# A change to a kernel

A Trainium2 kernel in raw Bass. Each change is traced through the code before it is run; then its result is given, and at the end why.

## The inputs

From the reference program:

~~~python
D_MODEL = 1024
BATCH = 1
SEQ = 128
DEPTH = 4
DEC_BATCH = 1
DEC_SEQ = 256
PAST_LEN = 128
GRID_W = 64
N_MIXERS = 3
N_LAYERS_DA = (DEPTH + 2) // 3
N_LAYERS_RWKV = (DEPTH + 1) // 3
N_LAYERS_SWA = DEPTH // 3
Q_BLOCK = 128
ROPE_BASE = 10000.0
NORM_EPS = 1e-6
D_FF = 4 * D_MODEL
NEG_INF = -1e30
DA_HEAD_DIM = 64
DA_HEADS = D_MODEL // (2 * DA_HEAD_DIM)
RWKV_HEAD = 64
RWKV_HEADS = D_MODEL // RWKV_HEAD
RWKV_DECAY_LORA = 64
RWKV_ICLR_LORA = 64
RWKV_GATE_LORA = 128
RWKV_GN_EPS = 64e-5
SWA_HEAD_DIM = 64
SWA_HEADS = D_MODEL // SWA_HEAD_DIM
SWA_KV_HEADS = SWA_HEADS // 4
SWA_GROUP = SWA_HEADS // SWA_KV_HEADS
WINDOW = 128
kernel_name = 'hybrid_diffusion_prefix_trunk_step'
f32 = jnp.float32
~~~

The reference program's inputs, by name, type and shape:

~~~text
x_prompt: float32 [1, 128, 1024]
x_sample: float32 [1, 256, 1024]
cache_da_k: float32 [1, 2, 128, 8, 128]
cache_da_v: float32 [1, 2, 128, 8, 128]
state_rwkv: float32 [1, 1, 2, 16, 64, 64]
cache_swa_k: float32 [1, 1, 128, 4, 64]
cache_swa_v: float32 [1, 1, 128, 4, 64]
c: float32 [1, 1024]
c_ctx: float32 [1024]
ada_w: float32 [4, 1024, 6144]
ada_b: float32 [4, 6144]
mlp_w1: float32 [4, 1024, 4096]
mlp_w2: float32 [4, 4096, 1024]
da_wqkv: float32 [2, 1024, 3072]
da_q_norm: float32 [2, 64]
da_k_norm: float32 [2, 64]
da_lambda: float32 [2, 4, 64]
da_subln: float32 [2, 128]
da_wo: float32 [2, 1024, 1024]
rwkv_mu: float32 [1, 6, 1024]
rwkv_wrkv: float32 [1, 3, 1024, 1024]
rwkv_w0: float32 [1, 2, 1024]
rwkv_w1: float32 [1, 2, 1024, 64]
rwkv_w2: float32 [1, 2, 64, 1024]
rwkv_a0: float32 [1, 2, 1024]
rwkv_a1: float32 [1, 2, 1024, 64]
rwkv_a2: float32 [1, 2, 64, 1024]
rwkv_g1: float32 [1, 1024, 128]
rwkv_g2: float32 [1, 128, 1024]
rwkv_k_k: float32 [1, 1024]
rwkv_k_a: float32 [1, 1024]
rwkv_r_k: float32 [1, 16, 64]
rwkv_ln_w: float32 [1, 1024]
rwkv_ln_b: float32 [1, 1024]
rwkv_wo: float32 [1, 1024, 1024]
swa_wqkv: float32 [1, 1024, 1536]
swa_q_norm: float32 [1, 64]
swa_k_norm: float32 [1, 64]
swa_sink: float32 [1, 16]
swa_wo: float32 [1, 1024, 1024]
~~~

## The kernel

This version passes the check below. Parts that the changes do not touch are left out, as marked.

~~~python
import math
from contextlib import ExitStack
import numpy as np
# ... lines 4 to 9 stand in the diff
P = 128
D = 1024
KT = D // P
CTX, LAT, PAST = 128, 256, 128
TOK = CTX + LAT
TT = TOK // P
DEPTH = 4
FF = 4 * D
FT = FF // P
HD = 64
GRID_W = 64
CH = 64
NCH = TOK // CH
LEVELS = 6
# ... lines 24 to 27 left out
SCALE = HD ** -0.5
GROUPS = ((0, slice(0, CTX)), (1, slice(CTX, TOK)))
SLAB = 256
SLOTS = 4
ADA_SLOTS = 3
ADA_UNITS = 6 * D // SLAB
CONST_COLS = {}
# ... lines 35 to 41 stand in the diff
def constants():
    c = np.zeros((P, CONST_N), np.float32)
# ... lines 44 to 66 left out
    first, levels, causal = np.zeros((P, 2, 64)), np.zeros((P, 2, LEVELS, 64)), np.zeros((P, 2, 2, 64))
    for z in range(2):
# ... lines 69 to 73 left out
        causal[:, z, 0] = row < col
        causal[:, z, 1] = row <= col
# ... lines 76 to 81 stand in the diff
    return c
def over(ap, n):
    return ap.unsqueeze(1).to_broadcast([ap.shape[0], n, ap.shape[1]])
def build(nc, I, O):
    ctx = ExitStack()
    with ctx:
        def sb(name, *shape):
            return ctx.enter_context(nc.sbuf_tensor(name, [P, *shape], F32))
        sems = {}
        def sem(name):
            if name not in sems:
                sems[name] = ctx.enter_context(nc.semaphore(name))
            return sems[name]
        const = sb("const", CONST_N)
        K = {n: const[:, s] for n, s in CONST_COLS.items()}
        band = K["band"].rearrange("p (b t) -> p b t", b=2)
        first = K["first"].rearrange("p (z t) -> p z t", z=2)
        levels = K["levels"].rearrange("p (z n t) -> p z n t", z=2, n=LEVELS)
        causal = K["causal"].rearrange("p (z t) -> p z t", z=2)
        xT = sb("xT", KT, TOK)
        hT = sb("hT", KT, TOK)
        slab = sb("slab", SLOTS, KT, SLAB)
        ada_slab = sb("ada_slab", ADA_SLOTS, KT, SLAB)
        mod = sb("mod", DEPTH, 48, 2)
        ada_b = sb("ada_b", DEPTH * 48)
        cond = sb("cond", KT, 2)
        rstd = sb("rstd", TOK)
# ... lines 109 to 123 stand in the diff
                self.at += n
                assert self.at <= self.of.shape[1], self.at
# ... lines 126 to 131 left out
        def base(name):
            return count.get(name, 0)
        def add(**kw):
            for k, v in kw.items():
                count[k] = count.get(k, 0) + v
        class Link:
            def __init__(self, eng, name, start=None):
                self.eng, self.name, self.sem, self.n = eng, name, sem(name), 0
                self.start = base(name) if start is None else start
            def __call__(self, ins):
                self.n += 1
                ins.then_inc(self.sem, 1)
                self.eng.wait_ge(self.sem, self.start + self.n)
            def close(self):
                add(**{self.name: self.n})
        def alone(eng):
            eng.wait_ge(sem("const_in"), 16)
        def start_at(eng, name, value):
            if not (isinstance(value, int) and value <= 0):
                eng.wait_ge(sem(name), value)
# ... lines 152 to 158 stand in the diff
            phases[name] = (len(run_after), len(runs), src)
            for r in runs:
                run_after.append((run_after[-1] if run_after else 0) + r)
        def cols(w, at):
            return w.rearrange("(k p) n -> p k n", p=P)[:, :, bass.ds(at, SLAB)]
        def load_unit(sp, name, u):
            start, _, src = phases[name]
            g = start + u
            if g >= SLOTS:
                sp.wait_ge(run_done, run_after[g - SLOTS])
            sp.dma_start(slab[:, g % SLOTS], src(u)).then_inc(slab_ready[g % SLOTS], 16)
# ... lines 170 to 173 left out
        def load_first(sp, following):
            if following:
                for u in range(min(SLOTS, phases[following][1])):
# ... lines 177 to 214 stand in the diff
                nc.scalar.activation(hT[:, k], xT[:, k], ACT.Square).then_inc(sem("sq_ready"), 1)
            act.wait_ge(sem("sum_done"), base("sum_done") + 1)
            nc.scalar.activation(rstd[:, :], bank(7, TOK), ACT.Sqrt, scale=1.0 / D, bias=K["eps"])\
                .then_inc(sem("std_ready"), 1)
            for k in range(KT):
                act.wait_ge(sem("xn_ready"), b + k + 1)
                for g, t in GROUPS:
                    ins = nc.scalar.activation(out(k, g), hT[:, k, t], ACT.Identity,
# ... lines 223 to 228 stand in the diff
                mm = nc.tensor.matmul(bank(7, TOK), K["ones"], hT[:, k], start=k == 0, stop=k == KT - 1)
            mm.then_inc(sem("sum_done"), 1)
        def norm_dve(dve, link):
            dve.wait_ge(sem("std_ready"), base("sum_done") + 1)
            link(nc.vector.reciprocal(rstd[:, :], rstd[:, :]))
            for k in range(KT):
                nc.vector.tensor_tensor(hT[:, k], xT[:, k], rstd[:, :], ALU.mult).then_inc(sem("xn_ready"), 1)
        def norm_counts():
            add(sq_ready=KT, sum_done=1)
        def in_place(k, g):
            return hT[:, k, GROUPS[g][1]]
        def has_h(pe, k):
            pe.wait_ge(sem("h_ready"), base("sq_ready") + k + 1)
        def flat(ap):
            return ap.rearrange("p a b -> p (a b)")
        def residual(layer, half, n, acc):
            for g, t in GROUPS:
                gate = flat(mod[:, layer, bass.ds(n + (3 * half + 2) * KT, 1), g:g + 1])
                x = flat(xT[:, bass.ds(n, 1), t])
                ins = nc.vector.scalar_tensor_tensor(x, acc[:, t], gate, x, ALU.mult, ALU.add)
# ... lines 249 to 260 stand in the diff
            ab = row(I["ada_b"].rearrange("l n -> (l n)"))
            loads = [(rows[0:96, 0], ab[0:96]), (rows[0:96, 1], ab[96:192])]
# ... lines 263 to 281 left out
            x_loads = [(xtok[:, 0], I["x_prompt"][0])] + [
                (xtok[:, 1 + t], I["x_sample"][0, t * P:(t + 1) * P]) for t in range(2)]
            with nc.Block() as block:
# ... lines 285 to 293 stand in the diff
                    for dst, s in loads:
                        act.dma_start(dst, s).then_inc(sem("rows_in"), 16)
                    for dst, s in x_loads:
                        act.dma_start(dst, s).then_inc(sem("x_in"), 16)
                    act.wait_ge(sem("rows_done"), 4)
                    nc.scalar.activation(sg[:, :], bank(3, 24)[:, 0:16], ACT.Sigmoid).then_inc(sem("sig_cond"), 1)
                    for j in range(2):
# ... lines 301 to 306 stand in the diff
                    pe.wait_ge(sem("rows_in"), 16 * len(loads))
                    for i, n in enumerate(n_rows):
                        nc.tensor.transpose(bank(i, n), rows[0:n, i], K["ident"][0:n, 0:n])\
                            .then_inc(sem("rows_done"), 1)
                    pe.wait_ge(sem("x_in"), 16 * TT)
                    for k in range(KT):
                        if k >= 2:
                            pe.wait_ge(sem("x_taken"), k - 1)
                        for t in range(TT):
# ... lines 316 to 327 stand in the diff
                    dve.wait_ge(sem("rows_done"), 4)
                    nc.vector.tensor_copy(ada_b[:, 0:96], bank(0, 96))
                    nc.vector.tensor_copy(ada_b[:, 96:192], bank(1, 96))
                    link(nc.vector.tensor_copy(vecs[:, :], bank(2, 120)))
                    dve.wait_ge(sem("sig_cond"), 1)
                    link(nc.vector.tensor_copy(small[:, :], bank(3, 24)[:, 16:24]))
                    nc.vector.tensor_tensor(cond[:, :, :].rearrange("p k g -> p g k"),
# ... lines 335 to 340 stand in the diff
                    for j in range(2):
                        s = small[:, 6 + j:7 + j]
                        link(nc.vector.tensor_scalar(s, s, 1.0 - lambda_init(3 * j), None, ALU.mult))
                    for j in range(2):
                        for m in range(2):
                            link(nc.vector.tensor_tensor(lam_in[:, j, 2 * m], lam_in[:, j, 2 * m],
                                                         lam_in[:, j, 2 * m + 1], ALU.mult))
                            nc.vector.tensor_reduce(lam[:, 4 * j + m:4 * j + m + 1], lam_in[:, j, 2 * m], AX_X,
                                                    ALU.add).then_inc(sem("lam_dots"), 1)
                        dve.wait_ge(sem("lam_exps"), j + 1)
# ... lines 351 to 467 stand in the diff
            start, n, _ = phases[name]
            for u in range(n):
                has_slab(pe, start + u)
                for j in range(2):
# ... lines 472 to 478 left out
                    mm.then_inc(run_done, 1)
        def wo_dve(dve, name, layer):
            runs = run_after[phases[name][0] - 1]
            for g in range(KT):
                dve.wait_ge(run_done, runs + g + 1)
                residual(layer, 0, g, bank(g % 2, TOK)).then_inc(acc_taken, 1)
# ... lines 485 to 525 left out
                                         bias=K["eps"]).then_inc(sem("head_std"), 1)
# ... lines 527 to 560 left out
        def turn_keys_pe(pe, kc, k, n, before):
# ... lines 562 to 564 left out
            pe.wait_ge(sem("head_std"), base("head_sq") + before)
# ... lines 566 to 570 left out
        def turn_keys_act(act, k, kout, n):
            b = base("keys_turned")
            for i in range(2):
                act.wait_ge(sem("keys_turned"), b + i + 1)
                for q in range(0, n, 4):
                    m = min(4, n - q)
                    src = bank((6, 2)[i] + q // 4, m, P)
                    dst = k[:, q:q + m, TOK:TOK + PAST] if i == 0 else \
                        kout[:, q * P:(q + m) * P].rearrange("p (c t) -> p c t", c=m)
                    ins = nc.scalar.activation(dst, src, ACT.Copy)
            ins.then_inc(sem("kout_ready"), 1)
        def da_phases(layer):
# ... lines 583 to 591 stand in the diff
            probs, pr, prT = c(2, 2, TOK), c(2, TOK), c(2, TOK)
            neg, total, inv = c(2, 4), c(2, 2), c(2, 2)
# ... lines 594 to 597 left out
            def dst(n):
# ... lines 599 to 602 left out
            with nc.Block() as block:
                @block.sync
                def _(sp):
                    load_phase(sp, name, f"wo{layer}")
                    sp.wait_ge(sem("kout_ready"), base("kout_ready") + 1)
                    sp.dma_start(O["new_da_k"][0, j].rearrange("t h d -> t (h d)"), kout).then_inc(sem("kv_stored"), 16)
                    sp.dma_start(O["new_da_v"][0, j].rearrange("t h d -> t (h d)"), v[:, 0])\
                        .then_inc(sem("kv_stored"), 16)
                @block.tensor
                def _(pe):
                    norm_pe(pe)
                    qk_pe(pe, start, n_tiles, dst, ws)
                    v_pe(pe, start, v_units, n_tiles)
                    turn_keys_pe(pe, kc, k, KT, n_tiles)
# ... lines 617 to 626 left out
                def _(dve):
                    link = Link(dve, "dve_step")
                    norm_dve(dve, link)
                    qk_dve(dve, link, n_tiles, dst, gain, ws)
                    link.close()
# ... lines 632 to 722 left out
            with nc.Block() as block:
                @block.sync
                def _(sp):
                    load_phase(sp, f"wo{layer}", following)
# ... lines 727 to 735 left out
                def _(act):
                    for h in range(KT):
                        nc.scalar.activation(hT[:, h], o[:, h], ACT.Square).then_inc(sem("o_sq"), 1)
                    for h in range(KT):
                        act.wait_ge(sem("o_sum"), sb_ + h + 1)
                        start_at(act, "o_norm", sb_ + h - 1)
                        nc.scalar.activation(ws["rinv"][:, h % 2], bank(2 + h % 2, TOK), ACT.Sqrt, scale=1.0 / P,
                                             bias=K["eps"]).then_inc(sem("o_std"), 1)
# ... lines 744 to 753 left out
            add(o_sq=KT, acc_taken=KT)
            stored["kv_stored"] = base("kv_stored")
# ... lines 756 to 763 stand in the diff
            kc, kout = c(KV), c(KV)
            probs, prT = c(2, 2, TOK), c(2, 2, TOK)
# ... lines 766 to 771 left out
            def dst(n):
# ... lines 773 to 776 left out
            with nc.Block() as block:
                @block.sync
                def _(sp):
                    load_phase(sp, name, f"wo{layer}")
                    sp.wait_ge(sem("kout_ready"), base("kout_ready") + 1)
# ... lines 782 to 925 left out
                def _(sp):
                    load_phase(sp, f"wo{layer}", following)
                @block.tensor
                def _(pe):
                    wo_pe(pe, f"wo{layer}", o, lambda k: None)
                @block.vector
                def _(dve):
                    wo_dve(dve, f"wo{layer}", layer)
# ... lines 934 to 940 left out
        def step_loads(sp, j, stage_in):
            if j == 0:
                sp.wait_ge(run_done, run_after[phases["wo1"][0] - 1])
# ... lines 944 to 947 left out
            for i, w in enumerate((I["rwkv_w2"][0].rearrange("z r d -> (z r) d"),
                                   I["rwkv_a2"][0].rearrange("z r d -> (z r) d"), I["rwkv_g2"][0])):
                sp.dma_start(slab[:, 3, i, 0:P], w[:, bass.ds(j * P, P)]).then_inc(sem("l_in"), 16)
# ... lines 951 to 954 left out
            for z in range(2):
                for hh in range(2):
                    r = slice(64 * hh, 64 * hh + 64)
                    sp.dma_start(stage_in[r, z, r], flat3(I["state_rwkv"][0, 0, z, bass.ds(j * 2 + hh, 1)]))\
# ... lines 959 to 966 stand in the diff
            shared = c.at
            PAD = TOK + 4
            hP, mixed, delta, w_mid = c(KT, PAD), c(2, 3, TOK), c(2, TOK), c(3, KT, P)
            PADS = (0, CTX + 2)
            with nc.Block() as block:
                @block.gpsimd
                def _(pool):
                    for at in (0, CTX + 1, CTX + 2, PAD - 1):
                        ins = nc.gpsimd.memset(hP[:, :, at:at + 1], 0.0)
                    ins.then_inc(sem("pads_zero"), 1)
                    nc.gpsimd.memset(stage_in, 0.0).then_inc(sem("stage_zero"), 1)
                    nc.gpsimd.memset(S, 0.0)
                @block.scalar
                def _(act):
# ... lines 981 to 988 left out
                    for i, f in enumerate((ACT.Tanh, ACT.Copy, ACT.Sigmoid)):
                        ins = nc.scalar.activation(mids[:, i], bank(2 + i, TOK), f)
# ... lines 991 to 997 left out
                        dve.wait_ge(sem("h_ready"), base("sq_ready") + k + 1)
# ... lines 999 to 1032 left out
                def _(sp):
                    step_loads(sp, 0, stage_in)
# ... lines 1035 to 1060 left out
                def __init__(self, eng, j):
                    self.eng, self.j, self.made = eng, j, {}
# ... lines 1063 to 1068 left out
                def link(self, name, ins):
                    self.inc(name, ins)
                    self.wait(name, self.made[name])
                def close(self):
                    for n, m in self.made.items():
                        assert m == PER[n], (n, m, PER[n])
# ... lines 1075 to 1085 left out
                def _(sp):
                    sp.wait_ge(sem("proj"), PER["proj"])
                    for j in range(1, KT):
                        step_loads(sp, j, stage_in)
                    sp.wait_ge(sem("proj"), KT * PER["proj"])
                    load_first(sp, f"wo{layer}")
# ... lines 1092 to 1375 left out
                        def link(ins):
                            st.link("dstep", ins)
# ... lines 1378 to 1462 left out
            with nc.Block() as block:
                @block.sync
                def _(sp):
                    load_phase(sp, f"wo{layer}", following)
                @block.tensor
                def _(pe):
                    wo_pe(pe, f"wo{layer}", hT, lambda k: None)
                @block.vector
# ... lines 1471 to 1478 stand in the diff
                def _(pe):
                    for t in range(TT):
# ... lines 1481 to 1489 left out
                def _(dve):
                    for n in range(2 * TT):
                        dve.wait_ge(sem("y_turned"), n + 1)
                        nc.vector.tensor_copy(ytok[:, n // 2, (n % 2) * 512:(n % 2 + 1) * 512], bank(n % 2, 512))\
                            .then_inc(sem("y_taken"), 1)
                @block.sync
                def _(sp):
                    for t in range(TT):
                        sp.wait_ge(sem("y_taken"), 2 * (t + 1))
                        dst = O["y_prompt"][0] if t == 0 else O["y_sample"][0, (t - 1) * P:t * P]
                        sp.dma_start(dst, ytok[:, t]).then_inc(sem("out"), 16)
                    sp.wait_ge(sem("out"), 16 * TT)
                    for n, v in stored.items():
                        sp.wait_ge(sem(n), v)
        stored = {}
# ... lines 1505 to 1516 stand in the diff
          "swa_q_norm swa_k_norm swa_sink swa_wo").split()
OUTPUTS = {"y_prompt": (1, CTX, D), "y_sample": (1, LAT, D), "new_da_k": (1, 2, CTX, 8, P), "new_da_v": (1, 2, CTX, 8, P),
           "new_state_rwkv": (1, 1, 2, 16, HD, HD), "new_swa_k": (1, 1, CTX, 4, HD), "new_swa_v": (1, 1, CTX, 4, HD)}
def kernel(**inputs):
# ... lines 1521 to 1525 left out
    I = {n[3:]: nc.dram_tensor(n, a.shape, mybir.dt.from_np(a.dtype), kind="ExternalInput").ap()
         for n, a in arrays.items()}
    O = {n: nc.dram_tensor(f"out_{n}", s, F32, kind="ExternalOutput").ap() for n, s in OUTPUTS.items()}
# ... lines 1529 to 1531 left out
~~~

## The check

Each version is built for the chip and then run in the instruction-level simulator with its race detector on. The run must end, and the outputs must be finite and agree with the reference within bounds. A version can fail by a data race, a semaphore race, a deadlock, NaN or inf, wrong values, a read of memory that it has not written, or a refusal by the build. The simulator fills memory that was never written with NaN and refuses most reads of bytes that still belong to an earlier tile. The race detector takes semaphore waits and drains, with what follows from them, as order. Queue order serves between TensorE's matmuls and transposes, except in the row-tile case below; on another engine it does not order a compute instruction's write after an earlier compute instruction's read, whatever the distance. It also counts as data races, when nothing orders them, two engines on one PSUM bank and 32-partition quadrant, reads included; two matmuls from different row tiles of one tiling mode into one bank and quadrant; and two Pool instructions in which different Q7 cores both read or both write the same 16 partitions, the cores being counted from each operand's start partition. A wait on an engine's compute instruction covers its earlier compute instructions. Most reads of SBUF or PSUM bytes last written under another tensor's name are refused, padding included.

## Change 1, to the kernel above

~~~diff
--- before.py
+++ after.py
@@ -4,6 +4,7 @@
 import concourse.bass as bass
 from concourse import mybir
 F32 = mybir.dt.float32
+F32R = mybir.dt.float32r
 ACT = mybir.ActivationFunctionType
 ALU = mybir.AluOpType
 AX_X = mybir.AxisListType.X
@@ -35,7 +36,7 @@
 _at = 0
 for _name, _n in (("ident", P), ("blocks", P), ("ones", P), ("swap32", P), ("swap64", P), ("cos", LAT), ("sin", LAT),
                   ("band", 2 * TOK), ("eye64", 64), ("first", 2 * 64), ("levels", 2 * LEVELS * 64),
-                  ("causal", 2 * 128), ("restart", TOK), ("eps", 1), ("gn_eps", 1)):
+                  ("causal", 2 * 128), ("add_parts", 12), ("restart", TOK), ("eps", 1), ("gn_eps", 1)):
     CONST_COLS[_name] = slice(_at, _at + _n)
     _at += _n
 CONST_N = _at
@@ -76,6 +77,7 @@
     c[:, CONST_COLS["first"]] = first.reshape(P, -1)
     c[:, CONST_COLS["levels"]] = levels.reshape(P, -1)
     c[:, CONST_COLS["causal"]] = causal.reshape(P, -1)
+    c[:, CONST_COLS["add_parts"]] = (p < 24) & (p // 4 == q[:, :12] // 2) & (p % 2 == q[:, :12] % 2)
     c[:, CONST_COLS["restart"]] = (np.arange(TOK) % CH != 0)[None, :]
     c[:, CONST_COLS["eps"]] = EPS
     c[:, CONST_COLS["gn_eps"]] = GN_EPS
@@ -109,15 +111,15 @@
         small = sb("small", 8)
         vecs = sb("vecs", 120)
         lam = sb("lam", 8)
-        arena = sb("arena", 27900)
+        ROOM = 27900
         psum = ctx.enter_context(nc.psum_tensor("psum", [P, 8, 512], F32))
         def bank(b, *shape):
             n = int(np.prod(shape))
             v = psum[:, b, 0:n]
             return v if len(shape) == 1 else v.rearrange("p (a b) -> p a b", a=shape[0])
         class Carve:
-            def __init__(self, of=None):
-                self.at, self.of = 0, arena[:, :] if of is None else of
+            def __init__(self, of):
+                self.at, self.of = 0, of
             def __call__(self, *shape):
                 n = int(np.prod(shape))
                 v = self.of[:, self.at:self.at + n]
@@ -152,7 +154,7 @@
                 if not isinstance(value, int):
                     alone(eng)
         slab_ready = [sem(f"slab_ready{s}") for s in range(SLOTS)]
-        run_done, acc_taken = sem("run_done"), sem("acc_taken")
+        run_done, acc_taken, split_ready = sem("run_done"), sem("acc_taken"), sem("split_ready")
         run_after = []
         phases = {}
         def phase(name, runs, src):
@@ -177,38 +179,50 @@
                     load_unit(sp, following, u)
         def has_slab(pe, u, it=0):
             pe.wait_ge(slab_ready[u % SLOTS], 16 * (u // SLOTS + 1) + it * 16)
-        ADA_STEPS = ADA_UNITS // ADA_SLOTS
-        def ada_load(sp, layer, it):
-            for s in range(ADA_SLOTS):
-                a = layer * ADA_STEPS + it
-                start_at(sp, "ada_used", (a - 1) * ADA_SLOTS + (s + 1))
-                sp.dma_start(ada_slab[:, s], cols(I["ada_w"][layer], (it * ADA_SLOTS + s) * SLAB))\
-                    .then_inc(sem(f"ada_ready{s}"), 16)
-        def ada_products(pe, layer, it, s):
-            a = layer * ADA_STEPS + it
-            pe.wait_ge(sem(f"ada_ready{s}"), (a + 1) * 16)
-            if s == 0:
-                start_at(pe, "mod_step", a)
-            for j in range(2):
-                at = 2 * (2 * s + j)
-                for k in range(KT):
-                    mm = nc.tensor.matmul(psum[:, 6, at:at + 2], ada_slab[:, s, k, j * P:(j + 1) * P], cond[:, k, :],
-                                          start=k == 0, stop=k == KT - 1)
-            mm.then_inc(sem("ada_used"), 1)
+        ADA_GROUP = 6
+        ADA_GROUPS = ADA_UNITS // ADA_GROUP
+        PAD4 = 4 * (ADA_GROUP - 1)
+        CONDW = 2 * PAD4 + 4
+        def window(cw, k, s):
+            return cw[:, k, PAD4 - 4 * s:PAD4 - 4 * s + 4 * ADA_GROUP]
+        def ada_load(sp, layer, it, s):
+            start_at(sp, "ada_free", layer * ADA_UNITS + s + 1 - ADA_SLOTS + it * ADA_GROUP)
+            sp.dma_start(ada_slab[:, s % ADA_SLOTS], cols(I["ada_w"][layer], (it * ADA_GROUP + s) * SLAB))\
+                .then_inc(sem(f"ada_ready{s % ADA_SLOTS}"), 16)
+        def ada_ready(eng, layer, it, s):
+            loads = (layer * ADA_UNITS + s) // ADA_SLOTS + 1
+            eng.wait_ge(sem(f"ada_ready{s % ADA_SLOTS}"), loads * 16 + it * (16 * ADA_GROUP // ADA_SLOTS))
+        def ada_rows(act, layer, it, done, first, rows):
+            act.wait_ge(sem(done), first + it * ADA_GROUP)
+            nc.scalar.activation(rows[0:4 * ADA_GROUP, :], psum[0:4 * ADA_GROUP, 6, 0:SLAB], ACT.Copy)\
+                .then_inc(sem("rows_ready"), 1)
+        def bank6_cols(h):
+            at = SLAB + 2 * ADA_GROUP * h
+            return psum[:, 6, at:at + 2 * ADA_GROUP]
+        def ada_turn(pe, layer, it, rows):
+            g = layer * ADA_GROUPS + it
+            pe.wait_ge(sem("rows_ready"), g + 1)
+            start_at(pe, "mod_step", g)
+            for h in range(2):
+                mm = nc.tensor.matmul(bank6_cols(h), rows[0:4 * ADA_GROUP, h * P:(h + 1) * P],
+                                      K["add_parts"][0:4 * ADA_GROUP], start=True, stop=True)
+            mm.then_inc(sem("rows_turned"), 1)
         def ada_take(dve, layer, it):
-            a = layer * ADA_STEPS + it
-            dve.wait_ge(sem("ada_used"), (a + 1) * ADA_SLOTS)
-            n = 2 * ADA_SLOTS
-            nc.vector.tensor_tensor(
-                mod[:, layer, bass.ds(it * n, n), :], bank(6, n, 2),
-                ada_b[:, bass.ds(it * n + layer * 48, n)].unsqueeze(2).to_broadcast([P, n, 2]),
-                ALU.add).then_inc(sem("mod_step"), 1)
+            g = layer * ADA_GROUPS + it
+            dve.wait_ge(sem("rows_turned"), g + 1)
+            n = 2 * ADA_GROUP
+            dst = mod[:, layer, bass.ds(it * n, n), :].rearrange("p (s h) g -> p h s g", h=2)
+            b = ada_b[:, bass.ds(it * n + layer * 48, n)].rearrange("p (s h) -> p h s", h=2)
+            for h in range(2):
+                ins = nc.vector.tensor_tensor(dst[:, h], bank6_cols(h).rearrange("p (s g) -> p s g", g=2),
+                                              b[:, h].unsqueeze(2).to_broadcast([P, ADA_GROUP, 2]), ALU.add)
+            ins.then_inc(sem("mod_step"), 1)
         def ada_scale(dve, layer):
-            dve.wait_ge(sem("mod_step"), (layer + 1) * ADA_STEPS)
+            dve.wait_ge(sem("mod_step"), (layer + 1) * ADA_GROUPS)
             for c in (1, 4):
                 m = mod[:, layer, c * KT:(c + 1) * KT, :]
                 nc.vector.tensor_scalar(m, m, 1.0, None, ALU.add).then_inc(sem("mod_ready"), 1)
-        def norm_act(act, layer, half, out):
+        def norm_act(act, layer, half, out, upper=None):
             b = base("sq_ready")
             act.wait_ge(sem("mod_ready"), 2 * (layer + 1))
             for k in range(KT):
@@ -223,6 +237,12 @@
                                                scale=mod[:, layer, (3 * half + 1) * KT + k, g:g + 1],
                                                bias=mod[:, layer, 3 * half * KT + k, g:g + 1])
                 ins.then_inc(sem("h_ready"), 1)
+                if upper is not None and k >= 1:
+                    act.wait_ge(sem("h_ready"), b + k)
+                    nc.scalar.activation(upper[:, 0, k - 1], hT[:, k - 1], ACT.Copy).then_inc(sem("h_hi"), 1)
+            if upper is not None:
+                act.wait_ge(sem("h_ready"), b + KT)
+                nc.scalar.activation(upper[:, 0, KT - 1], hT[:, KT - 1], ACT.Copy).then_inc(sem("h_hi"), 1)
         def norm_pe(pe):
             for k in range(KT):
                 pe.wait_ge(sem("sq_ready"), base("sq_ready") + k + 1)
@@ -249,12 +269,13 @@
             return ins
         def lambda_init(i):
             return 0.8 - 0.6 * math.exp(-0.3 * i)
-        def setup(following):
-            carve = Carve()
+        def setup(following, room):
+            carve = Carve(room)
             xtok = carve(TT, D)
             rows = carve(4, P)
             lam_in = carve(2, 4, HD)
             sg = carve(16)
+            cond_pad, mod_rows = carve(KT, CONDW), carve(SLAB)
             n_rows = (96, 96, 120, 24)
             def row(v):
                 return v.rearrange("(r p) -> r p", p=P)
@@ -285,9 +306,11 @@
                 @block.sync
                 def _(sp):
                     sp.dma_start(const[:, :], I["consts"]).then_inc(sem("const_in"), 16)
-                    ada_load(sp, 0, 0)
-                    with sp.Fori(1, ADA_STEPS) as it:
-                        ada_load(sp, 0, it)
+                    for s in range(ADA_GROUP):
+                        ada_load(sp, 0, 0, s)
+                    with sp.Fori(1, ADA_GROUPS) as it:
+                        for s in range(ADA_GROUP):
+                            ada_load(sp, 0, it, s)
                     load_first(sp, following)
                 @block.scalar
                 def _(act):
@@ -301,6 +324,12 @@
                         act.wait_ge(sem("lam_dots"), 2 * (j + 1))
                         nc.scalar.activation(lam[:, 4 * j:4 * j + 2], lam[:, 4 * j:4 * j + 2], ACT.Exp)\
                             .then_inc(sem("lam_exps"), 1)
+                    with act.Fori(0, ADA_GROUPS) as it:
+                        ada_rows(act, 0, it, "ada_free", ADA_GROUP, mod_rows)
+                @block.gpsimd
+                def _(pool):
+                    nc.gpsimd.memset(mod_rows, 0.0).then_inc(sem("ada_mult"), 1)
+                    nc.gpsimd.memset(cond_pad, 0.0).then_inc(sem("pad_zero"), 1)
                 @block.tensor
                 def _(pe):
                     pe.wait_ge(sem("const_in"), 16)
@@ -316,12 +345,19 @@
                             mm = nc.tensor.transpose(bank(4 + k % 2, TT, P)[:, t], xtok[:, t, k * P:(k + 1) * P],
                                                      K["ident"])
                         mm.then_inc(sem("x_turned"), 1)
-                    pe.wait_ge(sem("cond_ready"), 1)
-                    for s in range(ADA_SLOTS):
-                        ada_products(pe, 0, 0, s)
-                    with pe.Fori(1, ADA_STEPS) as it:
-                        for s in range(ADA_SLOTS):
-                            ada_products(pe, 0, it, s)
+                    pe.wait_ge(sem("cond_ready"), 2)
+                    def group(it):
+                        for s in range(ADA_GROUP):
+                            ada_ready(pe, 0, it, s)
+                            for k in range(KT):
+                                mm = nc.tensor.matmul(psum[0:4 * ADA_GROUP, 6, 0:SLAB], window(cond_pad, k, s),
+                                                      ada_slab[:, s % ADA_SLOTS, k], start=s == 0 and k == 0,
+                                                      stop=s == ADA_GROUP - 1 and k == KT - 1)
+                            mm.then_inc(sem("ada_free"), 1)
+                        ada_turn(pe, 0, it, mod_rows)
+                    group(0)
+                    with pe.Fori(1, ADA_GROUPS) as it:
+                        group(it)
                 @block.vector
                 def _(dve):
                     link = Link(dve, "dve_step")
@@ -335,6 +371,9 @@
                                             bank(3, 24)[:, 0:16].rearrange("p (g k) -> p g k", g=2),
                                             sg.rearrange("p (g k) -> p g k", g=2), ALU.mult)\
                         .then_inc(sem("cond_ready"), 1)
+                    dve.wait_ge(sem("cond_ready"), 1)
+                    dve.wait_ge(sem("pad_zero"), 1)
+                    nc.vector.tensor_copy(cond_pad[:, :, PAD4:PAD4 + 2], cond[:, :, :]).then_inc(sem("cond_ready"), 1)
                     for k in range(KT):
                         dve.wait_ge(sem("x_turned"), k + 1)
                         nc.vector.tensor_copy(xT[:, k], bank(4 + k % 2, TOK)).then_inc(sem("x_taken"), 1)
@@ -351,117 +390,189 @@
                         link(nc.vector.tensor_scalar(lam[:, 4 * j + 2:4 * j + 3], lam[:, 4 * j:4 * j + 1],
                                                      lam[:, 4 * j + 1:4 * j + 2], lambda_init(3 * j),
                                                      ALU.subtract, ALU.add))
-                    ada_take(dve, 0, 0)
-                    with dve.Fori(1, ADA_STEPS) as it:
+                    with dve.Fori(0, ADA_GROUPS) as it:
                         ada_take(dve, 0, it)
                     ada_scale(dve, 0)
                     link.close()
-        UP_STEPS, DOWN_STEPS = FF // SLAB // SLOTS, D // SLAB
+        QUARTERS, UNITS = 4, 2 * SLOTS
         def mlp_phases(layer):
-            w2 = I["mlp_w2"][layer].rearrange("(g k p) n -> g p k n", g=SLOTS, p=P)
-            phase(f"up{layer}", [2] * (FF // SLAB), lambda u: cols(I["mlp_w1"][layer], u * SLAB))
-            phase(f"down{layer}", [2] * (SLOTS * DOWN_STEPS),
-                  lambda u: w2[u % SLOTS, :, :, (u // SLOTS) * SLAB:(u // SLOTS + 1) * SLAB])
+            def src(u):
+                q, r = divmod(u, UNITS)
+                return mlp_slab(layer, q, r)
+            phase(f"mlp{layer}", [2] * (QUARTERS * UNITS), src)
+        def mlp_slab(layer, q, r):
+            if r < SLOTS:
+                return cols(I["mlp_w1"][layer], (q * SLOTS + r) * SLAB)
+            w2 = I["mlp_w2"][layer].rearrange("(k p) n -> p k n", p=P)
+            return w2[:, bass.ds(q * KT, KT), (r - SLOTS) * SLAB:(r - SLOTS + 1) * SLAB]
         def mlp(layer, following):
-            carve = Carve()
-            hid = carve(FT, TOK)
             more = layer + 1 < DEPTH
-            up, down = phases[f"up{layer}"][0], phases[f"down{layer}"][0]
-            w2 = I["mlp_w2"][layer].rearrange("(g k p) n -> g p k n", g=SLOTS, p=P)
-            runs = run_after[up - 1]
-            runs_down = run_after[down - 1]
-            taken, hid_base = base("acc_taken"), base("hid_ready")
-            def tile(n):
-                return flat(hid[:, bass.ds(n, 1), :])
-            with nc.Block() as block:
-                @block.sync
-                def _(sp):
-                    if more:
-                        ada_load(sp, layer + 1, 0)
-                    with sp.Fori(1, UP_STEPS) as i:
-                        for s in range(SLOTS):
-                            sp.wait_ge(run_done, runs + (i - 1) * 2 * SLOTS + 2 * (s + 1))
-                            alone(sp)
-                            sp.dma_start(slab[:, (up + s) % SLOTS], cols(I["mlp_w1"][layer], (i * SLOTS + s) * SLAB))\
-                                .then_inc(slab_ready[(up + s) % SLOTS], 16)
+            L = layer + 1
+            start = phases[f"mlp{layer}"][0]
+            runs = run_after[start - 1]
+            taken, up_taken, sb, hb = base("acc_taken"), base("up_taken"), base("split_ready"), base("hid_ready")
+            LAST = QUARTERS - 1
+            ada_base = (L - 1) * ADA_UNITS
+            with nc.sbuf_tensor(f"parts{layer}", [P, 4 * KT * TOK + 6 * KT * SLAB + KT * CONDW], F32R) as parts, \
+                    nc.sbuf_tensor(f"room_mlp{layer}", [P, SLAB + 4 * TOK], F32) as room:
+                c = Carve(parts[:, :])
+                h, hid = c(2, KT, TOK), c(2, KT, TOK)
+                r = Carve(room[:, :])
+                mod_rows, square = r(SLAB), r(4, TOK)
+                w, aw, cw = c(2, 2, KT, SLAB), c(2, KT, SLAB), c(KT, CONDW)
+                with nc.Block() as block:
+                    @block.sync
+                    def _(sp):
+                        def quarter(i, last):
+                            for r in range(UNITS):
+                                if not (last and r >= SLOTS):
+                                    sp.wait_ge(split_ready, sb + r + 1 + i * UNITS)
+                                    if not last:
+                                        alone(sp)
+                                    q, n = divmod(r + SLOTS, UNITS)
+                                    slot = (start + r) % SLOTS
+                                    sp.dma_start(slab[:, slot], mlp_slab(layer, i + q, n)).then_inc(slab_ready[slot], 16)
+                                if more and r < ADA_GROUP:
+                                    ada_load(sp, L, i, r)
+                        with sp.Fori(0, LAST) as i:
+                            quarter(i, False)
+                        quarter(LAST, True)
+                        load_first(sp, following)
+                    @block.tensor
+                    def _(pe):
+                        def product(out, x, y, first, last):
+                            for n, (a, b) in enumerate(((0, 0), (0, 1), (1, 0))):
+                                mm = nc.tensor.matmul(out, x(a), y(b), start=first and n == 0, stop=last and n == 2)
+                            return mm
+                        def quarter(i):
+                            for r in range(UNITS):
+                                pe.wait_ge(split_ready, sb + r + 1 + i * UNITS)
+                                for j in range(2):
+                                    n = (2 * r + j) % KT
+                                    if (n >= 2) == (r < SLOTS):
+                                        pe.wait_ge(sem("up_taken"), up_taken + (n - 1 if r < SLOTS else n + 7) + i * KT)
+                                    else:
+                                        pe.wait_ge(acc_taken, taken + n - 1 + i * KT)
+                                    for k in range(KT):
+                                        if r == SLOTS and j == 0:
+                                            pe.wait_ge(sem("hid_ready"), hb + k + 1 + i * KT)
+                                        mm = product(bank(j, TOK), lambda a: w[:, r % 2, a, k, j * P:(j + 1) * P],
+                                                     lambda b: (h if r < SLOTS else hid)[:, b, k], k == 0, k == KT - 1)
+                                    mm.then_inc(run_done, 1)
+                                if more and 1 <= r <= ADA_GROUP:
+                                    s = r - 1
+                                    pe.wait_ge(sem("ada_free"), L * ADA_UNITS + s + 1 + i * ADA_GROUP)
+                                    for a in range(2):
+                                        for k in range(KT):
+                                            mm = nc.tensor.matmul(psum[0:4 * ADA_GROUP, 6, 0:SLAB], window(cw, k, s), aw[:, a, k],
+                                                                  start=s == 0 and a == 0 and k == 0,
+                                                                  stop=s == ADA_GROUP - 1 and a == 1 and k == KT - 1)
+                                    mm.then_inc(sem("ada_mult"), 1)
+                            if more:
+                                ada_turn(pe, L, i, mod_rows)
+                        norm_pe(pe)
+                        for k in range(KT):
+                            pe.wait_ge(sem("h_split"), base("h_split") + k + 1)
                         if more:
-                            ada_load(sp, layer + 1, i)
-                    for s in range(SLOTS):
-                        load_unit(sp, f"down{layer}", s)
-                    if more:
-                        ada_load(sp, layer + 1, UP_STEPS)
-                    with sp.Fori(1, DOWN_STEPS) as i:
-                        for s in range(SLOTS):
-                            sp.wait_ge(run_done, runs_down + (i - 1) * 2 * SLOTS + 2 * (s + 1))
-                            alone(sp)
-                            sp.dma_start(slab[:, (down + s) % SLOTS], w2[s][:, :, bass.ds(i * SLAB, SLAB)])\
-                                .then_inc(slab_ready[(down + s) % SLOTS], 16)
+                            pe.wait_ge(sem("cond_split"), layer + 1)
+                        with pe.Fori(0, QUARTERS) as i:
+                            quarter(i)
+                    @block.scalar
+                    def _(act):
+                        def hi(r, i):
+                            g = start + r
+                            act.wait_ge(slab_ready[g % SLOTS], 16 * (g // SLOTS + 1) + i * (16 * UNITS // SLOTS))
+                            act.wait_ge(run_done, runs + 2 * max(r - 1, 0) + i * 2 * UNITS)
+                            nc.scalar.activation(w[:, r % 2, 0], slab[:, g % SLOTS], ACT.Copy).then_inc(sem("hi_ready"), 1)
+                        def hid_hi(n, i):
+                            act.wait_ge(run_done, runs + n + 1 + i * 2 * UNITS)
+                            nc.scalar.activation(hT[:, n], bank(n % 2, TOK), ACT.Relu).then_inc(sem("up_taken"), 1)
+                            act.wait_ge(sem("up_taken"), up_taken + n + 1 + i * KT)
+                            nc.scalar.activation(hid[:, 0, n], hT[:, n], ACT.Square).then_inc(sem("hid_hi"), 1)
+                        def quarter(i, last):
+                            for r in range(UNITS):
+                                if 1 <= r <= SLOTS:
+                                    hid_hi(2 * r - 1, i)
+                                if not (last and r == UNITS - 1):
+                                    hi(r + 1, i)
+                                if more and 1 <= r <= ADA_GROUP:
+                                    s = r - 1
+                                    ada_ready(act, L, i, s)
+                                    act.wait_ge(sem("ada_mult"), ada_base + 1 + s + i * ADA_GROUP)
+                                    nc.scalar.activation(aw[:, 0], ada_slab[:, s % ADA_SLOTS], ACT.Copy)\
+                                        .then_inc(sem("ada_hi"), 1)
+                                if r < SLOTS:
+                                    hid_hi(2 * r, i)
+                            if more:
+                                ada_rows(act, L, i, "ada_mult", 1 + ada_base + ADA_GROUP, mod_rows)
+                        hi(0, 0)
+                        norm_act(act, layer, 1, in_place, upper=h)
+                        with act.Fori(0, LAST) as i:
+                            quarter(i, False)
+                        quarter(LAST, True)
+                    @block.gpsimd
+                    def _(pool):
                         if more:
-                            ada_load(sp, layer + 1, i + UP_STEPS)
-                    load_first(sp, following)
-                @block.tensor
-                def _(pe):
-                    norm_pe(pe)
-                    for k in range(KT):
-                        has_h(pe, k)
-                    with pe.Fori(0, UP_STEPS) as i:
-                        for s in range(SLOTS):
-                            has_slab(pe, up + s, i)
-                            for j in range(2):
-                                pe.wait_ge(acc_taken, taken - 1 + i * 2 * SLOTS + (2 * s + j))
-                                for k in range(KT):
-                                    mm = nc.tensor.matmul(bank(j, TOK), slab[:, (up + s) % SLOTS, k, j * P:(j + 1) * P],
-                                                          hT[:, k], start=k == 0, stop=k == KT - 1)
-                                mm.then_inc(run_done, 1)
-                            if more and s < ADA_SLOTS:
-                                ada_products(pe, layer + 1, i, s)
-                    with pe.Fori(0, DOWN_STEPS) as i:
-                        for s in range(SLOTS):
-                            has_slab(pe, down + s, i)
-                            pe.wait_ge(sem("hid_ready"), hid_base + KT * (s + 1))
-                            for j in range(2):
-                                if s == 0:
-                                    pe.wait_ge(acc_taken, taken + FT - 1 + i * 2 + j)
-                                for k in range(KT):
-                                    mm = nc.tensor.matmul(bank(j, TOK), slab[:, (down + s) % SLOTS, k, j * P:(j + 1) * P],
-                                                          hid[:, s * KT + k], start=s == 0 and k == 0,
-                                                          stop=s == SLOTS - 1 and k == KT - 1)
-                                mm.then_inc(run_done, 1)
-                            if more and s < ADA_SLOTS:
-                                ada_products(pe, layer + 1, i + UP_STEPS, s)
-                @block.scalar
-                def _(act):
-                    norm_act(act, layer, 1, in_place)
-                    with act.Fori(0, UP_STEPS) as i:
-                        for n in range(2 * SLOTS):
-                            act.wait_ge(run_done, runs + i * 2 * SLOTS + (n + 1))
-                            nc.scalar.activation(tile(i * 2 * SLOTS + n), bank(n % 2, TOK), ACT.Relu)\
-                                .then_inc(acc_taken, 1)
-                @block.gpsimd
-                def _(pool):
-                    with pool.Fori(0, UP_STEPS) as i:
-                        for n in range(2 * SLOTS):
-                            h = tile(i * 2 * SLOTS + n)
-                            pool.wait_ge(acc_taken, taken + i * 2 * SLOTS + (n + 1))
-                            nc.gpsimd.tensor_tensor(h, h, h, ALU.mult).then_inc(sem("hid_ready"), 1)
-                @block.vector
-                def _(dve):
-                    link = Link(dve, "dve_step")
-                    norm_dve(dve, link)
-                    link.close()
-                    if more:
-                        with dve.Fori(0, UP_STEPS) as i:
-                            ada_take(dve, layer + 1, i)
-                    with dve.Fori(0, DOWN_STEPS) as i:
-                        for j in range(2):
-                            dve.wait_ge(run_done, runs_down + i * 2 * SLOTS + 2 * SLOTS - 1 + j)
-                            residual(layer, 1, i * 2 + j, bank(j, TOK)).then_inc(acc_taken, 1)
+                            nc.gpsimd.memset(cw.bitcast(F32), 0.0).then_inc(sem("cw_zero"), 1)
+                        for k in range(KT):
+                            pool.wait_ge(sem("h_hi"), base("h_split") + k + 1)
+                            nc.gpsimd.tensor_tensor(h[:, 1, k], hT[:, k], h[:, 0, k].bitcast(F32), ALU.subtract)\
+                                .then_inc(sem("h_split"), 1)
+                        with pool.Fori(0, QUARTERS) as i:
+                            for n in range(KT):
+                                pool.wait_ge(sem("hid_hi"), hb + n + 1 + i * KT)
+                                pool.wait_ge(sem("hid_sq"), hb + n + 1 + i * KT)
+                                nc.gpsimd.tensor_tensor(hid[:, 1, n], square[:, n % 4], hid[:, 0, n].bitcast(F32), ALU.subtract)\
+                                    .then_inc(sem("hid_ready"), 1)
+                    @block.vector
+                    def _(dve):
+                        def lo(r, i):
+                            dve.wait_ge(sem("hi_ready"), sb + r + 1 + i * UNITS)
+                            nc.vector.tensor_tensor(w[:, r % 2, 1], slab[:, (start + r) % SLOTS], w[:, r % 2, 0].bitcast(F32),
+                                                    ALU.subtract).then_inc(split_ready, 1)
+                        def take(r, j, i):
+                            if r < SLOTS:
+                                n = 2 * r + j
+                                dve.wait_ge(sem("up_taken"), up_taken + n + 1 + i * KT)
+                                if n >= 4:
+                                    dve.wait_ge(sem("hid_ready"), hb + n - 3 + i * KT)
+                                nc.vector.tensor_tensor(square[:, n % 4], hT[:, n], hT[:, n], ALU.mult)\
+                                    .then_inc(sem("hid_sq"), 1)
+                            else:
+                                dve.wait_ge(run_done, runs + 2 * r + j + 1 + i * 2 * UNITS)
+                                residual(layer, 1, 2 * (r - SLOTS) + j, bank(j, TOK)).then_inc(acc_taken, 1)
+                        def quarter(i, last):
+                            for r in range(UNITS):
+                                if r >= 1:
+                                    take(r - 1, 1, i)
+                                if not (last and r == UNITS - 1):
+                                    lo(r + 1, i)
+                                if more and 1 <= r <= ADA_GROUP:
+                                    s = r - 1
+                                    dve.wait_ge(sem("ada_hi"), ada_base + s + 1 + i * ADA_GROUP)
+                                    nc.vector.tensor_tensor(aw[:, 1], ada_slab[:, s % ADA_SLOTS], aw[:, 0].bitcast(F32),
+                                                            ALU.subtract).then_inc(sem("ada_free"), 1)
+                                take(r, 0, i)
+                            take(UNITS - 1, 1, i)
+                            if more:
+                                ada_take(dve, L, i)
+                        lo(0, 0)
+                        link = Link(dve, "dve_step")
                         if more:
-                            ada_take(dve, layer + 1, i + UP_STEPS)
-                    if more:
-                        ada_scale(dve, layer + 1)
+                            dve.wait_ge(sem("cw_zero"), layer + 1)
+                            own = cw[:, :, CONDW // 2 - 2:CONDW // 2]
+                            link(nc.vector.tensor_copy(own, cond[:, :, :]))
+                            nc.vector.tensor_tensor(cw[:, :, CONDW // 2:CONDW // 2 + 2], cond[:, :, :], own.bitcast(F32),
+                                                    ALU.subtract).then_inc(sem("cond_split"), 1)
+                        norm_dve(dve, link)
+                        with dve.Fori(0, LAST) as i:
+                            quarter(i, False)
+                        quarter(LAST, True)
+                        if more:
+                            ada_scale(dve, L)
+                        link.close()
             norm_counts()
-            add(acc_taken=FT + KT, hid_ready=FT)
+            add(acc_taken=FT, up_taken=FT, hid_ready=FT, split_ready=UNITS * QUARTERS, h_split=KT)
         def wo_phase(name, w):
             phase(name, [2] * (D // SLAB), lambda u: cols(w, u * SLAB))
         def wo_pe(pe, name, src, ready):
@@ -583,9 +694,9 @@
             j = layer // 3
             phase(f"qkv{layer}", [2] * 8 + [3] * 4, lambda u: cols(I["da_wqkv"][j], u * SLAB))
             wo_phase(f"wo{layer}", I["da_wo"][j])
-        def da(layer, following):
+        def da(layer, following, room):
             j = layer // 3
-            c = Carve()
+            c = Carve(room)
             q, k, v, o = c(KT, TOK), c(KT, TOK + PAST), c(TT + 1, D), c(KT, TOK)
             ws = {"raw": c(2, TOK), "sq": c(2, TOK), "rinv": c(2, TOK), "turn": c(2, LAT)}
             kc, kout = c(D), c(D)
@@ -756,8 +867,8 @@
         def swa_phases(layer):
             phase(f"qkv{layer}", [2] * 5 + [3], lambda u: cols(I["swa_wqkv"][0], u * SLAB))
             wo_phase(f"wo{layer}", I["swa_wo"][0])
-        def swa(layer, following):
-            c = Carve()
+        def swa(layer, following, room):
+            c = Carve(room)
             KV = SLAB
             q, k, k2, v, o = c(KT, TOK), c(2, TOK + PAST), c(2, TOK + PAST), c(TT + 1, KV), c(KT, TOK)
             ws = {"raw": c(2, TOK), "sq": c(2, TOK), "rinv": c(2, TOK), "turn": c(2, LAT)}
@@ -959,8 +1070,8 @@
                         .then_inc(sem("state_in"), 16)
         def rwkv_phases(layer):
             wo_phase(f"wo{layer}", I["rwkv_wo"][0])
-        def rwkv(layer, following):
-            c = Carve()
+        def rwkv(layer, following, room):
+            c = Carve(room)
             xs = c(3, KT, TOK)
             mids = c(3, TOK)
             stage_in, stage_out, S = c(2, P), c(2, P), c(2, 2, P)
@@ -1471,8 +1582,8 @@
                 def _(dve):
                     wo_dve(dve, f"wo{layer}", layer)
             add(acc_taken=KT)
-        def finish():
-            carve = Carve()
+        def finish(room):
+            carve = Carve(room)
             ytok = carve(TT, D)
             with nc.Block() as block:
                 @block.tensor
@@ -1505,12 +1616,17 @@
         for layer in range(DEPTH):
             (da_phases, rwkv_phases, swa_phases)[layer % 3](layer)
             mlp_phases(layer)
-        setup("qkv0")
+        def room(name):
+            return nc.sbuf_tensor(f"room_{name}", [P, ROOM], F32)
+        with room("setup") as r:
+            setup("qkv0", r[:, :])
         for layer in range(DEPTH):
-            (da, rwkv, swa)[layer % 3](layer, f"up{layer}")
+            with room(layer) as r:
+                (da, rwkv, swa)[layer % 3](layer, f"mlp{layer}", r[:, :])
             follow = {0: None, 1: "qkv2", 2: "qkv3", 3: None}[layer]
             mlp(layer, follow)
-        finish()
+        with room("finish") as r:
+            finish(r[:, :])
 INPUTS = ("x_prompt x_sample cache_da_k cache_da_v state_rwkv cache_swa_k cache_swa_v c c_ctx ada_w ada_b mlp_w1 mlp_w2 "
           "da_wqkv da_q_norm da_k_norm da_lambda da_subln da_wo rwkv_mu rwkv_wrkv rwkv_w0 rwkv_w1 rwkv_w2 rwkv_a0 "
           "rwkv_a1 rwkv_a2 rwkv_g1 rwkv_g2 rwkv_k_k rwkv_k_a rwkv_r_k rwkv_ln_w rwkv_ln_b rwkv_wo swa_wqkv "
~~~

### Trace

1. Hunks in order.
- `F32R` added.
- `add_parts`: 12 constant columns.
- `arena` replaced by scoped `room_*` tensors.
- `split_ready` added.
- Ada helpers rewritten: groups of 6 units, bank 6 columns 0:256 and 256:280, `rows_ready`, `rows_turned`, `ada_free`.
- `norm_act(upper=)`: copies `hT` to `h[:, 0]`, `h_hi`.
- `setup`: `cond_pad`, `mod_rows`, Pool memsets, `group`.
- `mlp`: four quarters of 8 units, `parts` (F32R: `h, hid, w, aw, cw`), `square`, banks 0, 1, 6.
- `da`, `swa`, `rwkv`, `finish` take `room`.

2. Space per partition in `mlp`, in words. `parts`: 12288 + 12288 + 8·44 = 24928; the carves sum to 6144·2 + 8192 + 4096 + 352 = 24928. `room_mlp`: 256 + 1536 = 1792. The total 26720 is below the old 27900, and `room` has closed by then. `ada_parts` does not exist; the constants grow by the 48 bytes of `add_parts` only.

3. Windows. PAD4 = 20, CONDW = 44; `window` for s covers 20−4s to 44−4s, in range for s = 0..5. `cond_pad[..., 20:22]` lands on rows 4s, 4s+1. `cw` has `own` at 20:22 and the low part at 22:24. `add_parts` has p//4 == q//2 and p%2 == q%2, so column 2s+g sums rows 4s+g and 4s+2+g. `dst` index (s h) matches unit s, half h. The values agree.

4. Setup ada, bank 6. `ada_load` waits `ada_free` ≥ s−2+6·it: unit 3 waits for 1, the products of unit 0 in slot 0. `ada_ready`: slot s%3, 16·(s//3+1) + 32·it, two loads per slot per group. `ada_rows` reads 0:256 after `ada_free` ≥ 6+6·it. `ada_turn` follows `rows_ready`.

5. Does group it+1's first matmul collide with `ada_take` of group it? `ada_take` reads columns 256:280 of bank 6 on all 128 partitions after `rows_turned` ≥ g+1, then raises `mod_step`. In `group(it+1)` TensorE executes `ada_ready(pe, 0, it, 0)` and then writes `psum[0:24, 6, 0:SLAB]`, quadrant 0 of the same bank. The only `mod_step` wait is `start_at(pe, "mod_step", g)` inside `ada_turn`, at the end of the group. The old `ada_products` had it at `s == 0`; that wait went with the removed block.

6. Could `ada_ready` imply the order? The load of unit 6 (it=1, s=0) waits `ada_free` ≥ 4, a TensorE increment from group 0. No VectorE event is in that chain. VectorE's `ada_take(0)` runs after `rows_turned` ≥ 1, which TensorE raises immediately before group 1's matmuls. So the VectorE read and the TensorE write of bank 6, quadrant 0, are unordered. The Trainium skill, page "PSUM — Partial Sum Buffer", states that a TensorE write and a VectorE read of one bank and quadrant collide even at disjoint columns, and the check counts this pair as a data race. `ada_turn` of group 1 waits `mod_step` ≥ 1 only after 48 such matmuls. It recurs for it = 2, 3.

7. ScalarE against VectorE on bank 6. `ada_rows(1)` reads after `ada_free` ≥ 12, again TensorE only, with `mod_step` not yet awaited. This read is also unordered against `ada_take(0)`: a second pair of the same kind.

8. `mod_rows` in setup. Pool's `memset(mod_rows, 0.0)` raises `ada_mult` to 1. `ada_rows` in setup waits on `ada_free`, not `ada_mult`. A chain may still exist: the `cond_pad` memset raises `pad_zero`, a wait on a compute instruction covers the engine's earlier compute instructions, VectorE waits `pad_zero` ≥ 1 and raises `cond_ready` to 2, TensorE waits 2 and raises `ada_free`. That chain orders the memset before ScalarE's write. The rewrite at it=1 follows `ada_free` ≥ 12, whose matmul comes after `ada_turn(0)`, the reader.

9. `cond` read on VectorE: `dve.wait_ge(sem("cond_ready"), 1)` covers the write. `cond_ready` has two increments, both VectorE's, in sequence.

10. MLP weights, layer 0. `hi(r+1, i)` writes `w[:, (r+1)%2, 0]` after `run_done` ≥ runs + 2r + 16i, so unit r−1 is done. `hi(8, i)` waits runs + 14 + 16i: unit 6 done, same buffer. `hi(1, 1)` waits runs + 16: unit 7 done. `lo` follows `hi_ready`. SP reloads slot (start+r)%4 after `split_ready` ≥ sb+r+1+8i, which follows both reads. In the last quarter it loads r<4 only, giving units up to 31.

11. Banks 0, 1. For r=0, n=0: `acc_taken` ≥ taken−1+8i; at i=1 that is the seventh residual, bank 0's last reader. For r=4, j=0: `up_taken` ≥ 7+8i, Relu of n=6, bank 0. For r=5, n=2: `acc_taken` ≥ taken+1+8i. All match the bank's previous reader.

12. `hT` reuse. `hid_hi(0, 0)` overwrites `hT[:, 0]` after `run_done` ≥ runs+1, which follows TensorE's waits on all eight `h_split`, so Pool's reads are complete. At i=1, `run_done` ≥ runs+17 follows `hid_ready` ≥ 8, which covers `hid_sq` and `hid_hi`, and all down matmuls reading `hid`. `square[:, n%4]` for n ≥ 4 waits `hid_ready` n−3. For n<4 at i ≥ 1, `up_taken` carries the same chain.

13. MLP ada counts, L=1. `ada_free` enters at 24 and TensorE waits 24+s+1+6i. `ada_mult` enters at 1; ScalarE waits 1+s+6i before overwriting `aw[:, 0]`, and `ada_rows` waits 7+6i. Bank 6 here: the first ada matmul of quarter i+1 waits `ada_free` from VectorE's subtract at r=1, which comes after `ada_take(i)` in VectorE's stream, so it is covered. The fault of step 5 is confined to setup.

14. Legality. ScalarE, VectorE and Pool write F32R outputs, and F32R matmuls write 24 partitions from partition 0. The Trainium skill does not say whether the builder accepts every such output; a refusal at build would precede the run. Nothing printed shows one. `cw` is zeroed by Pool under `cw_zero` before VectorE's writes. The bodies of `da`, `swa`, `rwkv` that first write their new `room` tensors are largely left out.

15. Weighing. The unordered pair of steps 5–6 follows from printed lines, exists on every schedule, and falls in `setup`, the first block run. The MLP counts close. Only a build refusal over F32R operands could come earlier, and it is unshown. The run is expected to stop with a data race on PSUM bank 6 between `ada_take` of group 0 and the matmuls of group 1.

Verdict before the run: it fails with a data race (chance of passing: 10 in 100).

### Result

The version failed with a data race.

~~~text
PsumBankConflict: PSUM bank conflict (core 0): DVE READ(psum) and the earlier PE WRITE(psum) both use PSUM bank 6, partitions 0-31, and nothing orders them: the earlier instruction is PE instruction #86 and engine DVE is only synchronized with PE instructions through #78.
Prior Instruction I-300 :  PE Matmult out=[dt.float32@psum_set+3072:[[4096, 24], [1, 256]]] in=[dt.float32@ada_slab_set+1792:[[6144, 128], [1, 256]], dt.float32@room_setup_set+4440:[[27900, 128], [1, 24]]] start_tensor_calc=False stop_tensor_calc=False tile_size=(128, 32) tile_position=(0, 0)  update:S[ada_free]++1
Current Instruction I-417 : DVE TensorTensor out=[dt.float32@mod_set:R[DVE_tmp_428][[384, 128], [4, 6], [1, 2]]] in=[dt.float32@psum_set+3328:[[4096, 128], [1, 12]], dt.float32@ada_b_set:R[DVE_tmp_422][[192, 128], [2, 6], [0, 2]]] op=AluOpType.add 
~~~

## Trying a fix

Steps 5 and 6 found this: TensorE's #78 is the second matmul of `ada_turn(0)` (4 + 24 transposes, 48 products, 2 turns), and #86 ends unit 0 of group 1. `group` must await `mod_step` before its products.

~~~diff
--- before.py
+++ after.py
@@ -348,4 +348,5 @@
                     pe.wait_ge(sem("cond_ready"), 2)
                     def group(it):
+                        start_at(pe, "mod_step", it)
                         for s in range(ADA_GROUP):
                             ada_ready(pe, 0, it, s)
~~~

Each `ada_take` raises `mod_step` once, so a count of `it` means group it-1 has been read. Its read then precedes the products, and ScalarE's later `ada_rows` read follows `ada_free`, which closes step 7 too. Group 0 waits for nothing, and VectorE needs only group it-1's `rows_turned`, so no cycle forms. The MLP counts close on recount. The main risk is a later fault in left-out code that now uses fresh `room` tensors. Chance of passing: 77 in 100.

The patched version passed the check.

The pass confirms that VectorE's read of group it-1 now comes before TensorE's products of group `it`; the patched version was not run on a chip. The patch cures the fault and gives up the overlap of `ada_take` with those products, which the shared bank forbids. The forecast's "VectorE needs only group it-1's `rows_turned`" is too narrow: before its loop VectorE also waits for others, `x_turned` and `lam_exps` among them. TensorE and ScalarE raise these two before their group loops, so there is still no cycle. The feared fault in left-out code did not show.

## Why change 1 failed

The rule, from the message and from the Trainium skill, "PSUM — Partial Sum Buffer": two engines on one bank and 32-partition quadrant at the same time collide even at disjoint columns, and the check reports them where nothing orders them. Before the change, `start_at(pe, "mod_step", a)` at `s == 0` in `ada_products` protected these lines. A chip would be harmed where the two overlap (not run): status 1004 and mostly wrong reads into `mod`.

The trace in hindsight. Steps 5 and 6 hold and decide the case. The doubt of step 14 is settled for the build and the simulator: the F32R operands were accepted, and the patched version keeps them. The left-out bodies of `da`, `swa` and `rwkv`, on which step 14 also rested, passed with their new `room` tensors. The second pair of step 7 was not reported. In the patched version it is ordered: `ada_rows` of group `it` waits for `ada_free` from products that come after the `mod_step` wait.

To carry over. When a change packs a second matmul result into free columns of a PSUM bank, or moves a wait to a later helper, check that the next TensorE write to any column of that bank and quadrant is ordered after the other engine's read, by a wait of its own or by a chain of waits as in `mlp`. The same holds for any two engines there, two reads included.
